# A change to a kernel

A Trainium2 kernel in raw Bass. Each change is traced through the code before it is run; then its result is given, and at the end why.

## The inputs

From the reference program:

~~~python
D_MODEL = 1024
BATCH = 1
SEQ = 256
DEPTH = 1
CHUNK = 64
D_MIX = D_MODEL
ATTN_HEADS = 8
ATTN_KV_HEADS = 2
HEAD_DIM = 64
ATTN_GROUP = ATTN_HEADS // ATTN_KV_HEADS
WINDOW = 128
WIN_CHUNKS = WINDOW // CHUNK
BAND = (WIN_CHUNKS + 1) * CHUNK
D_ATTN = ATTN_HEADS * HEAD_DIM
D_KV = ATTN_KV_HEADS * HEAD_DIM
POOL_WINDOWS = (2, 4, 8, 16)
POOL_GROUPS = len(POOL_WINDOWS)
D_POOL = D_MIX - D_ATTN
POOL_GROUP_DIM = D_POOL // POOL_GROUPS
D_IN = D_ATTN + 2 * D_KV + D_POOL
REL_BUCKETS = 32
REL_MAX_DIST = 128
PEER_KEYS = 128
PEER_EXPERTS = PEER_KEYS * PEER_KEYS
PEER_HEADS = 8
PEER_TOPK = 16
PEER_QDIM = 256
PEER_HALF = PEER_QDIM // 2
PEER_TOKEN_BLOCK = 128
EPS = 1e-6
NEG_INF = -1e30
N_HEADS = 8
HEAD_DIM_2 = D_MODEL // N_HEADS
ATTN_WIDTH = N_HEADS * HEAD_DIM_2
ROT_DIM = HEAD_DIM_2 // 4
ROPE_THETA = 500000.0
MOBA_BLOCK = 256
MOBA_TOPK = 3
Q_CHUNK = 32
LRU_WIDTH = D_MODEL
LRU_BLOCKS = 4
LRU_BLOCK_WIDTH = LRU_WIDTH // LRU_BLOCKS
CONV_WIDTH = 4
LRU_C = 8.0
def setup_inputs(seed=0):
    out = dict(first_inputs(seed))
    for name, value in second_inputs(seed + 1).items():
        if name != "x":
            out[name + "_2"] = value
    return out
def setup_inputs(seed=0):
    import zlib
    import numpy as np
    out = dict(_drawn_inputs(seed))
    spreads = {}
    factors = {'norm1_g': 3.441,
     'q_norm_g': 8.0,
     'k_norm_g': 8.0,
     'attn_sinks': 8.0,
     'pool_scale': 11.863,
     'norm2_g': 56.696,
     'b_rg_a_2': 64.0,
     'b_rg_i_2': 64.0,
     'rel_bias': 3.382,
     'attn_pre_norm_2': 6.232,
     'attn_post_norm_2': 32.027,
     'conv_b_2': 43.223,
     'mlp_pre_norm_2': 28.8,
     'mlp_post_norm_2': 33.855}
    for name, (base, spread) in spreads.items():
        noise = np.random.default_rng([zlib.crc32(name.encode()), seed]).standard_normal(out[name].shape)
        drawn = base * np.exp(spread * noise) if base else spread * noise
        out[name] = jnp.asarray(drawn.astype(out[name].dtype))
    for name, factor in factors.items():
        out[name] = (out[name] * factor).astype(out[name].dtype)
    return out
~~~

## The kernel

This version passes the check below. Parts that the changes do not touch are left out, as marked.

~~~python
import itertools
import math
from contextlib import ExitStack
import numpy as np
import concourse.bass as bass
from concourse import mybir
F32 = mybir.dt.float32
F32R = mybir.dt.float32r
U32 = mybir.dt.uint32
ALU = mybir.AluOpType
ACT = mybir.ActivationFunctionType
AX = mybir.AxisListType.X
P = 128
SEQ = 256
NT = SEQ // P
D = 1024
NC_ = D // P
EPS = 1e-6
NEG = -1e30
FLT_LOW = -3.0e38
HEADS = 8
KV = 2
HD = 64
QK_COLS = (HEADS + KV) * HD
CHUNK = 64
REL_LO = -(P + P - 1)
REL_N = 384
POOL_WINDOWS = (2, 4, 8, 16)
PH = 8
TOPK = 16
NKEYS = 128
SLOTS = NT * TOPK
TOPK_STAGES = 16
ROT = 32
HD2 = 128
RING = 4
SPLIT = 4
AHEAD = 3
QUERIES_FIRST = 2
LAST = 4
SLOTS_PER_QUERY = 8
LATE_FROM = 20
RESIDUAL_AT = 99
FIRST_QUERY_SLOTS = (12, 16)
GRING = 8
APART = 2
FIRST_LO_DVE = 2
W_Q, W_KV, W_P, W_OUT, W_PQ = 0, 4, 6, 10, 18
W_X2, W_QK2, W_G2, W_V2, W_GATES = 34, 42, 58, 66, 74
SPLIT_LATE = W_PQ + QUERIES_FIRST + 2
PRIOR = {13: 5, 14: 6, 15: 7, 16: 4, 17: 9, 18: 8, 19: 9, 20: 12, 21: 13, 22: 14, 23: 15, 24: 16}
OWN_HOME = (8, 9, 10, 11, 12, 114, 115)
W_BA, W_BL, W_OUT2, W_MLP, W_END = 90, 98, 106, 114, 178
HELD = range(W_X2 - 4, W_X2)
F_P, F_PQ, F_X2, F_QK2, F_RG, F_G2, F_GATES = 0, 2, 18, 26, 42, 58, 66
F_BA, F_BL, F_UP = 82, 90, 98
C_N1, C_PS, C_AP, C_CW, C_CB, C_BA, C_BI, C_LAM, C_MP, C_QG, C_N2, C_END = 0, 8, 12, 20, 52, 60, 68, 76, 84, 92, 94, 102
def turn_of(n):
    return n if n < HELD[0] else n - len(HELD)
def bc(ap, axis, n):
    a = ap.unsqueeze(axis)
    shape = list(a.shape)
    shape[axis] = n
    return a.broadcast_to(shape)
def topk_at(h, t):
    return (2 * h + t if h < 2 else h + 2) * TOPK_STAGES
def gates_at(h, t):
    return 2 * h + t + 1 if h < 2 else h + 3
def xn_at(k, t, half=1):
    return 1 + 2 * t + half if k == 1 else 5 if t == 0 else 6 + half
def p_at(b, t, hh=0):
    return 4 + t if b else 1 if t == 0 else 2 + hh
HALVES = [slice(0, 512), slice(512, 1024)]
PARTS = [(2, 1), (3, 0), (3, 1), (4, 0), (4, 1)]
def part_at(r, t):
    return 2 * PARTS.index((r, t))
def norm_at(r, t):
    return 2 * r + t
def build(nc, A, out):
    ctx = ExitStack()
    with ctx:
        def sb(name, shape, dt=F32):
            return ctx.enter_context(nc.sbuf_tensor(name, shape, dt))
        def sem(name):
            return ctx.enter_context(nc.semaphore(name))
        ps = ctx.enter_context(nc.psum_tensor("ps", [P, 8, 512], F32))
        def banks(b, n=1):
            return ps[:, b:b + n, :].rearrange("p b n -> p (b n)")
        ring = sb("ring", [P, RING, 1024])
        held = sb("held", [P, len(HELD), 1024])
        x = sb("x", [P, NT, D])
        xn = sb("xn", [P, NT, D])
        w_hl = sb("w_hl", [P, SPLIT, 2, NC_, P], F32R)
        extra_hl = sb("extra_hl", [P, 2, NC_, P], F32R)
        xT = sb("xT", [P, 2, NC_, SEQ], F32R)
        with nc.sbuf_tensor("arena", [P, 16384], F32) as arena:
            pass
        sb("arena_lower", [P, 8192])
        late_hl = sb("late_hl", [P, 2, 2, NC_, P], F32R)
        yT = sb("yT", [P, 2, NC_, SEQ], F32R)
        with nc.sbuf_tensor("arena2", [P, 6144], F32) as arena2:
            pass
        pq_hl = sb("pq_hl", [P, 2, 2, NC_, P], F32R)
        sb("arena2_upper", [P, 2048])
        bias = sb("bias", [P, HEADS, SEQ])
        causal = sb("causal", [P, SEQ])
        prob = sb("prob", [P, 3072])
        row_gain = sb("row_gain", [P, D])
        ident = sb("ident", [P, P])
        cols = sb("cols", [P, C_END])
        sinks = sb("sinks", [P, HEADS])
        rel_sb = sb("rel_sb", [32, HEADS])
        iota16 = sb("iota16", [P, TOPK])
        ssq = sb("ssq", [P, NT])
        part_ssq = sb("part_ssq", [P, NT])
        part_eps = sb("part_eps", [P, NT])
        half_ssq = sb("half_ssq", [P, NT])
        half_eps = sb("half_eps", [P, NT])
        mlp_eps = sb("mlp_eps", [P, NT])
        root_spare = sb("root_spare", [P, 1])
        eps_col = sb("eps_col", [P, 1])
        root = sb("root", [P, NT])
        rinv = sb("rinv", [P, NT])
        acts = sb("acts", [P, 2 * SLOTS])
        gel = sb("gel", [P, 2 * SLOTS])
        rden = sb("rden", [P, NT, HEADS])
        sp = sb("sp", [P, 8, 8])
        s8 = sb("s8", [P, 8])
        s8n = sb("s8n", [P, 8])
        def view(buf, at, *dims):
            n = math.prod(dims)
            names = " ".join(f"d{i}" for i in range(len(dims)))
            return buf[:, at:at + n].rearrange(
                f"p ({names}) -> p {names}", **{f"d{i}": v for i, v in enumerate(dims)})
        qk_ss, qk_root = acts[:, 0:20], acts[:, 20:40]
        qk_inv = view(acts, 40, 2, 10)
        qk_eps = acts[:, 60:62]
        new_ssq, new_mean = acts[:, 60:62], acts[:, 62:64]
        mx, negm, den, sinkm = (view(gel, 16 * i, NT, HEADS) for i in range(4))
        qn = view(arena, 0, NT, 5, P)
        qk_sq = view(arena, 1280, NT, QK_COLS)
        q_pool = view(arena, 2048, NT, 4, P)
        rel_tab = view(arena, 2560, REL_N)
        pp = view(arena, 3072, 4, SEQ)
        band = view(arena, 4096, 4, SEQ + P)
        pool_w = view(arena, 5632, 4, P)
        qT = view(arena, 6144, NT, 4, P)
        kT = view(arena, 7168, SEQ)
        v1 = view(arena, 7424, NT, KV, 2, HD)
        qpT = view(prob, 2048, 2, 2, SEQ)
        uv_ring = view(arena, 0, GRING, 2 * D)
        uv_at = (2, 1, 0, 3, 4, 5, 6, 7)
        q_rows = [view(arena, 3072, SEQ), view(prob, 2560, SEQ)]
        q0T = [view(arena, 3328, 2, P), qpT[:, 0, :, P:SEQ]]
        onehot = view(arena, 12288, REL_N)[0:32]
        projT = view(arena, 0, 48, SEQ)
        rg_w = view(arena, 12288, 4, 1024)
        v2 = xn
        sc_all = view(arena2, 0, PH, 4 * NKEYS)
        subk = view(arena2, 4096, 2 * PH, NKEYS)
        xc = view(arena2, 0, 8, SEQ)
        Rg = view(arena2, 2048, 8, SEQ)
        Ig = view(arena2, 4096, 8, SEQ)
# ... lines 164 to 167 left out
        a_sq = view(arena, 12288, 8, SEQ)
# ... lines 169 to 179 left out
        scw2 = view(bias_flat, 512, 4, NKEYS)
        cand = view(bias_flat, 1024, NT, 256)
        cand2 = view(bias_flat, 1536, NT, 256)
        diag = view(prob, 0, GRING, P)
        eq = view(prob, 1024, 4, TOPK, TOPK)
# ... lines 185 to 192 left out
        idx_all = sb("idx_all", [P, PH, SLOTS], U32)
# ... lines 194 to 205 left out
        w_ready = [sem(f"w_ready{i}") for i in range(RING)]
        held_ld = [sem(f"held_ld{i}") for i in range(len(HELD))]
        w_used, w_hi, w_lo, rgw_ld = map(sem, ("w_used", "w_hi", "w_lo", "rgw_ld"))
# ... lines 209 to 213 left out
        part_sq, gained_done, first_half_done = map(sem, ("part_sq", "gained_done", "first_half_done"))
        xn_done, tr_done, xT_act, xT_dve = map(sem, ("xn_done", "tr_done", "xT_act", "xT_dve"))
        rel_mm, rel_cp = sem("rel_mm"), sem("rel_cp")
        qksq_done, v1_done, qkms, qkroot, qkinv_s, qn_done = map(
            sem, ("qksq_done", "v1_done", "qkms", "qkroot", "qkinv_s", "qn_done"))
        rg_done, proj_evac, gated_evac = map(sem, ("rg_done", "proj_evac", "gated_evac"))
        qkT_done, qkT_evac = sem("qkT_done"), sem("qkT_evac")
        pool_mm, q_pool_done, band_mm, pool_evac, pool_lo = map(
            sem, ("pool_mm", "q_pool_done", "band_mm", "pool_evac", "pool_lo"))
        q0_mm, q0_rows, q0_turned, q0_evac = map(sem, ("q0_mm", "q0_rows", "q0_turned", "q0_evac"))
        sc0_done, sc0_evac, half_sq = map(sem, ("sc0_done", "sc0_evac", "half_sq"))
        s_done, s_evac, mx_step, negm_done, exp_done, den_step, p_done = map(
            sem, ("s_done", "s_evac", "mx_step", "negm_done", "exp_done", "den_step", "p_done"))
        pT_done, pT_evac, pv_done, aT_done, aT_lo = map(
            sem, ("pT_done", "pT_evac", "pv_done", "aT_done", "aT_lo"))
        mix_added = sem("mix_added")
        spx, spa = sem("spx"), sem("spa")
        sc_done, sc_evac = sem("sc_done"), sem("sc_evac")
        tk, half_decoded, first_index = sem("tk"), sem("half_decoded"), sem("first_index")
        ex_done, gates_done = sem("ex_done"), sem("gates_done")
        uv_ready = [sem(f"uv_ready{i}") for i in range(GRING)]
        v_apart = [sem(f"v_apart{i}") for i in range(APART)]
        dots_done, gel_done, w_done, diag_made, v_used = map(
            sem, ("dots_done", "gel_done", "w_done", "diag_made", "v_used"))
        x2_done = sem("x2_done")
        last_diag = sem("last_diag")
        v2_act, v2_dve = sem("v2_act"), sem("v2_dve")
        swap_ld = [sem(f"swap_ld{n}") for n in range(2)]
        rope_step, rope_done, g_evac = map(sem, ("rope_step", "rope_done", "g_evac"))
        conv_step, a_done, th_done, lru_step, sqrt_done, hl_done, hid_sq = map(
            sem, ("conv_step", "a_done", "th_done", "lru_step", "sqrt_done", "hl_done", "hid_sq"))
        hl_hi, hl_lo, hid_hi = sem("hl_hi"), sem("hl_lo"), sem("hid_hi")
        gt_step, merged_done, sums_done = sem("gt_step"), sem("merged_done"), sem("sums_done")
        post_step, hid_done = map(sem, ("post_step", "hid_done"))
        hid_main, hid_sum = sem("hid_main"), sem("hid_sum")
        def tr_banks(k, t):
            return banks(0 if k == 1 else 2 + 2 * t if k == 3 else 2 * t, 2)
        def small(k, t):
            at = 448 + 16 * k + 8 * t
            return banks(7)[:, at:at + HEADS]
        sink_top, row_top, esink = (lambda t: small(0, t)), (lambda t: small(1, t)), (lambda t: small(2, t))
        def turn_bank(b, g):
            return 4 + g % 2 if b else (0, 1, 2, 3, 6, 7)[g]
        def split_pair(n):
            if n in (W_P + 2, W_P + 3):
                return pq_hl[:, n - W_P - 2]
            if n in (W_PQ, W_PQ + 1):
                return pq_hl[:, n - W_PQ]
            if n in (W_OUT, W_OUT + 1):
                return late_hl[:, n - W_OUT]
            if n in (W_OUT + 2, W_PQ + 2) or n >= W_MLP and (n - W_MLP) % 16 == 0:
                return extra_hl
            if n >= W_MLP and (n - W_MLP) % 16 == 1:
                return pq_hl[:, 0]
            if n == W_OUT + 7:
                return xT[:, :, :, P:SEQ]
            return w_hl[:, n % SPLIT]
        def raw(n):
            at = held[:, n - HELD[0], :] if n in HELD else ring[:, turn_of(n) % RING, :]
            return at.rearrange("p (c n) -> p c n", n=P)
        def up_main(m):
            return banks(m % 4)[:, 0:SEQ]
        def up_rest(m):
            return banks(m % 4)[:, SEQ:2 * SEQ]
        def scores_of(h):
            return sc_all[:, h, :] if h else sc_head0
        def turn_cols(n, count):
            at = n % (2 * SLOTS)
            return slice(at, at + count)
        def uv_slot(n):
            return uv_ring[:, uv_at[n % GRING], :]
        def hold(eng, s, value):
            eng.wait_ge(s, value)
            eng.sem_inc(passed[eng.engine], 1)
        passed = {nc.gpsimd.engine: sem("passed_pool"), nc.vector.engine: sem("passed_dve")}
        block = ctx.enter_context(nc.Block())
        @block.sync
        def _(sp_):
            sp_.dma_start(x[:, 0, 0:512], A["x"][:, 0, 0:512]).then_inc(x_half, 16)
            sp_.dma_start(x[:, 0, 512:D], A["x"][:, 0, 512:D]).then_inc(x_ld[0], 16)
            sp_.dma_start(ring[:, 0, :], A["weights"][0]).then_inc(w_ready[0], 16)
            sp_.dma_start(x[:, 1, :], A["x"][:, 1, :]).then_inc(x_ld[1], 16)
            for n in range(1, RING):
                sp_.dma_start(ring[:, n, :], A["weights"][n]).then_inc(w_ready[n], 16)
            def next_weight(n):
                sp_.wait_ge(w_lo, n - RING + 1)
                sp_.dma_start(ring[:, n % RING, :], A["weights"][n]).then_inc(w_ready[n % RING], 16)
            sp_.dma_start(sinks[:], A["sinks"].broadcast_to([P, HEADS])).then_inc(sinks_ld, 16)
            sp_.wait_ge(rel_cp, 1)
            sp_.dma_start(rel_dram, rel_tab[0:HEADS, :]).then_inc(rel_st, 16)
            for n in range(RING, HELD[0]):
                next_weight(n)
                if n == W_PQ + 5:
                    for k, m in enumerate(HELD):
                        sp_.dma_start(held[:, k, :], A["weights"][m]).then_inc(held_ld[k], 16)
                if n == 10:
                    sp_.dma_start(pool_w[:], A["pool_w"]).then_inc(pool_ld, 16)
                    sp_.dma_start(band[:], A["band"]).then_inc(pool_ld, 16)
                if n == 12:
                    sp_.dma_start(row_gain[:], A["norm2_g"].broadcast_to([P, D])).then_inc(row_ld, 16)
                if n == 14:
                    sp_.dma_start(subk[:], A["subkeys"]).then_inc(subk_ld, 16)
            sp_.wait_ge(v_apart[APART - 1], 16)
            with sp_.Fori(0, (W_END - W_X2) // RING) as j:
                for s in range(RING):
                    n = W_X2 + s
                    sp_.wait_ge(w_lo, j * RING + (n - RING + 1))
                    at = turn_of(n) % RING
                    sp_.dma_start(ring[:, at, :], A["weights"][j * RING + n]).then_inc(w_ready[at], 16)
        @block.gpsimd
        def _(pool):
            pool.memset(ident[:], 0.0).then_inc(const_ready, 1)
            pool.memset(causal[:], 0.0).then_inc(const_ready, 1)
            pool.memset(root_spare[:], 0.0).then_inc(spare_set, 1)
            pool.memset(eps_col[:], EPS).then_inc(spare_set, 1)
            pool.iota(iota16[:], [[1, TOPK]], base=0, channel_multiplier=0,
                      allow_small_or_imprecise_dtypes=True).then_inc(const_ready, 1)
            pool.wait_ge(const_ready, 3)
            pool.affine_select(out=ident[:], in_=ident[:], compare_op=ALU.not_equal, fill=1.0, base=0,
                               pattern=[[-1, P]], channel_multiplier=1).then_inc(const_ready, 1)
            pool.affine_select(out=causal[:], in_=causal[:], compare_op=ALU.is_ge, fill=NEG, base=P,
                               pattern=[[-1, SEQ]], channel_multiplier=1).then_inc(const_ready, 1)
            def split_lo(n, i=None, step=8):
                if i is None:
                    pool.wait_ge(w_hi, n + 1)
                else:
                    hold(pool, w_hi, i * step + (n + 1))
                pair = split_pair(n)
                pool.tensor_tensor(pair[:, 1], raw(n), pair[:, 0].bitcast(F32), ALU.subtract).then_inc(w_lo, 1)
            pool.wait_ge(w_lo, FIRST_LO_DVE)
            for n in range(FIRST_LO_DVE, W_PQ + QUERIES_FIRST):
                split_lo(n)
            def gather(h, c):
                n = h * SLOTS + c
                if n >= GRING:
                    pool.wait_ge(v_used, n - GRING + 1)
                if n >= PH * SLOTS - APART:
                    pool.indirect_dma_start(uv_slot(n)[:, 0:D], None, A["peer_u"],
                                            bass.IndirectOffsetOnAxis(idx_all[:, h, c:c + 1], 0))\
                        .then_inc(uv_ready[n % GRING], 16)
                    return
                pool.indirect_dma_start(uv_slot(n), None, A["peer_uv"],
                                        bass.IndirectOffsetOnAxis(idx_all[:, h, c:c + 1], 0))\
                    .then_inc(uv_ready[n % GRING], 16)
            for h in range(PH):
                for c in range(SLOTS):
                    if h == 0 and c == 0:
                        pool.wait_ge(band_mm, 2)
                    if h == 0 and c == 0:
                        pool.wait_ge(first_index, 2)
                    elif h < 2 and (c == TOPK or c == (h == 0)):
                        pool.wait_ge(half_decoded, 9 * (2 * h + c // TOPK + 1))
                    elif h < 2 and c % (TOPK // 2) == 0:
                        pool.wait_ge(tk, topk_at(h, c // TOPK) + TOPK_STAGES)
                    elif c == 0:
                        pool.wait_ge(tk, topk_at(h, 0) + TOPK_STAGES)
                    if h == 0 and c == 2:
                        pool.wait_ge(pv_done, 4)
                    if h == 0 and c == 4:
                        pool.wait_ge(w_used, W_OUT + 2)
                    if h == 0 and c == 6:
                        pool.wait_ge(w_used, W_OUT + 8)
                    gather(h, c)
            for k in range(APART):
                c = SLOTS - APART + k
                pool.indirect_dma_start(uv_slot(PH * SLOTS - APART + k)[:, D:2 * D], None, A["peer_v"],
                                        bass.IndirectOffsetOnAxis(idx_all[:, PH - 1, c:c + 1], 0))\
                    .then_inc(v_apart[k], 16)
            pool.wait_ge(w_lo, W_X2)
            for n in range(W_X2, W_X2 + 8):
                split_lo(n)
            with pool.Fori(0, (W_MLP - W_X2) // 8 - 1) as i:
                for n in range(W_X2 + 8, W_X2 + 16):
                    split_lo(n, i)
            with pool.Fori(0, (W_END - W_MLP) // 16) as i:
                for n in range(W_MLP, W_MLP + 16):
                    split_lo(n, i, 16)
        @block.scalar
        def _(act):
            act.dma_start(cols[:], A["cols"]).then_inc(cols_ld, 16)
            act.dma_start(onehot[:], A["onehot"]).then_inc(cst_ld, 16)
            act.dma_start(rel_sb[:], A["rel_bias"]).then_inc(cst_ld, 16)
            def square_sum(t, src):
                act.activation(xn[:, t, :], src, ACT.Square, accum_out=ssq[:, t:t + 1]).then_inc(sq_done, 1)
            tables = itertools.count()
            def load_table(func):
                n = next(tables)
                if n:
                    act.wait_ge(table_asked, n)
                act.activation(root_spare[:], eps_col[:], func).then_inc(table_asked, 1)
            def load_root_table():
                load_table(ACT.Sqrt)
            def square_root(r, t):
                act.wait_ge(sq_done, norm_at(r, t) + 1)
                eps = eps_col[:]
                if r == 1:
                    act.wait_ge(half_sq, 2 * t + 2)
                    eps = half_eps[:, t:t + 1]
                if (r, t) in PARTS:
                    act.wait_ge(part_sq, part_at(r, t) + 2)
                    eps = part_eps[:, t:t + 1]
                act.activation(root[:, t:t + 1], ssq[:, t:t + 1], ACT.Sqrt, bias=eps,
                               scale=1.0 / D).then_inc(root_done, 1)
            def first_half_square(r, t, src):
                act.activation(xn[:, t, 0:512], src, ACT.Square, accum_out=part_ssq[:, t:t + 1]).then_inc(part_sq, 1)
                act.wait_ge(part_sq, part_at(r, t) + 1)
                act.activation(part_eps[:, t:t + 1], part_ssq[:, t:t + 1], ACT.Identity,
                               bias=mlp_eps[:, t:t + 1] if r == 4 else eps_col[:],
                               scale=1.0 / D).then_inc(part_sq, 1)
            def second_half_square(t, src):
                act.activation(xn[:, t, 512:D], src, ACT.Square, accum_out=ssq[:, t:t + 1]).then_inc(sq_done, 1)
            def split_hi(n, i=None, step=8):
                def at(value, scale):
                    return value if i is None else i * scale + value
                if n in HELD:
                    act.wait_ge(held_ld[n - HELD[0]], 16)
                else:
                    act.wait_ge(w_ready[turn_of(n) % RING], at(16 * (turn_of(n) // RING + 1), step // RING * 16))
                if n >= SPLIT and n not in OWN_HOME:
                    act.wait_ge(w_used, at(PRIOR.get(n, n - SPLIT) + 1, step))
                act.activation(split_pair(n)[:, 0], raw(n), ACT.Identity).then_inc(w_hi, 1)
            def evac_xT(k, t, gain, chunks=range(NC_)):
                for c in chunks:
                    if c % 4 == 0:
                        act.wait_ge(tr_done, 4 * k + 2 * t + c // 4 + 1)
                    i = act.activation(xT[:, 0, c, t * P:(t + 1) * P],
                                       tr_banks(k, t)[:, c * P:(c + 1) * P], ACT.Identity,
                                       scale=1.0 if gain is None else cols[:, gain + c:gain + c + 1])
                    if c % 4 == 3:
                        i.then_inc(xT_act, 1)
            def evac_proj(f, dst, func=ACT.Identity, bias=0.0):
                return act.activation(dst, banks(f % 2)[:, 0:SEQ], func, bias=bias)
            act.wait_ge(spare_set, 2)
            load_root_table()
            act.wait_ge(cols_ld, 16)
            evac_xT(0, 0, C_N1, range(0, 4))
            split_hi(0)
            evac_xT(0, 0, C_N1, range(4, NC_))
            evac_xT(0, 1, C_N1, range(0, 4))
            split_hi(1)
            evac_xT(0, 1, C_N1, range(4, NC_))
            split_hi(2)
            act.wait_ge(rel_st, 16)
            act.dma_start(bias[:], bass.AP(tensor=rel_dram.tensor, offset=1,
                                           ap=[[1, P], [REL_N, HEADS], [1, SEQ]])).then_inc(bias_ld, 16)
            split_hi(3)
            for t in range(NT):
                act.wait_ge(x_ld[t], 16)
                square_sum(t, x[:, t, :])
                square_root(0, t)
            act.wait_ge(root_done, norm_at(0, 1) + 1)
            act.activation(qk_eps, root[:], ACT.Square, scale=math.sqrt(EPS)).then_inc(qk_eps_done, 1)
            for n in range(4, W_P):
                split_hi(n)
            for n in range(W_P, W_P + 3):
                split_hi(n)
            act.wait_ge(w_used, W_KV + 2)
            for t in range(NT):
                act.activation(qk_sq[:, t, 0:512], banks(4 + t), ACT.Square).then_inc(qksq_done, 1)
                act.activation(qk_sq[:, t, 512:640], banks(6 + t)[:, 0:P], ACT.Square).then_inc(qksq_done, 1)
            for t in range(NT):
                act.wait_ge(inv_done, norm_at(0, t) + 1)
                for half in range(2):
                    i = act.activation(v1[:, t, :, half, :], banks(6 + t)[:, P:2 * P].rearrange("p (k d) -> p k d", d=HD),
                                       ACT.Identity, scale=rinv[:, t:t + 1])
                i.then_inc(v1_done, 1)
            split_hi(W_P + 3)
            act.wait_ge(qkms, 1)
            act.wait_ge(qk_eps_done, 1)
            for t in range(NT):
                act.activation(qk_root[:, 10 * t:10 * t + 10], qk_ss[:, 10 * t:10 * t + 10], ACT.Sqrt,
                               bias=qk_eps[:, t:t + 1], scale=1.0 / HD).then_inc(qkroot, 1)
            act.wait_ge(spx, 2)
# ... lines 487 to 532 left out
            def pool_rows_out(t):
                act.wait_ge(pool_mm, t + 1)
                act.activation(q_pool[:, t].rearrange("p a b -> p (a b)"), banks(7 if t else 1), ACT.Identity,
                               scale=rinv[:, t:t + 1]).then_inc(q_pool_done, 1)
            def pooled_out(t):
                act.wait_ge(band_mm, t + 1)
                for g in range(4):
                    act.activation(yT[:, 0, 4 + g, t * P:(t + 1) * P], banks(1 if t else 6)[:, g * P:(g + 1) * P], ACT.Identity,
                                   scale=cols[:, C_PS + g:C_PS + g + 1]).then_inc(pool_evac, 1)
            exponentials(0, 0, lambda: pool_features(2))
            pool_features(3)
            split_hi(W_OUT + 4)
            pool_rows_out(0)
            evac_probT(0, range(0, 1))
            pooled_out(0)
            split_hi(W_OUT + 5)
            for kv in range(KV):
                heads_out(0, kv)
            for n in range(W_OUT + 6, W_PQ + QUERIES_FIRST):
                split_hi(n)
            exponentials(0, 1)
            load_root_table()
            def mix_first_square(t):
                act.wait_ge(mix_added, 2 * t + 1)
                act.activation(xn[:, t, 0:512], x[:, t, 0:512], ACT.Square,
                               accum_out=half_ssq[:, t:t + 1]).then_inc(half_sq, 1)
                act.wait_ge(half_sq, 2 * t + 1)
                act.activation(half_eps[:, t:t + 1], half_ssq[:, t:t + 1], ACT.Identity, bias=eps_col[:],
                               scale=1.0 / D).then_inc(half_sq, 1)
            def mix_second_square(t):
                act.wait_ge(mix_added, 2 * t + 2)
                act.activation(xn[:, t, 512:D], x[:, t, 512:D], ACT.Square,
                               accum_out=ssq[:, t:t + 1]).then_inc(sq_done, 1)
                square_root(1, t)
            evac_xT(1, 0, C_N2)
            mix_first_square(0)
            mix_second_square(0)
            pool_rows_out(1)
            def query(m):
                act.wait_ge(w_used, W_PQ + m + 1)
                act.activation(qpT[:, m // 2 % 2, m % 2, :], banks((F_PQ + m) % 2)[:, 0:SEQ],
                               ACT.Identity).then_inc(proj_evac, 1)
            def first_queries(t):
                if t == 0:
                    act.wait_ge(q0_mm, 1)
                else:
                    act.wait_ge(w_used, W_PQ + 2)
                act.copy(q_rows[t], banks(6 * t)[:, 0:SEQ]).then_inc(q0_rows, 1)
            def turned_queries(t):
                act.wait_ge(q0_turned, t + 1)
                act.copy(q0T[t],
                         banks(6 * t + 1)[:, 0:SEQ].rearrange("p (m n) -> p m n", n=P)).then_inc(q0_evac, 1)
            def first_scores(t):
                act.wait_ge(sc0_done, t + 1)
                act.copy(sc_head0[:, t * SEQ:(t + 1) * SEQ], banks(6 * t)[:, SEQ:2 * SEQ]).then_inc(sc0_evac, 1)
            def scores_out(hh):
                act.wait_ge(sc_done, hh)
                act.activation(sc_all[:, hh, :], banks(6 + hh % 2), ACT.Identity).then_inc(sc_evac, 1)
            def gate_exps(h, tiles=range(NT)):
                act.wait_ge(tk, topk_at(h, tiles[0]) + 9)
                act.wait_ge(inv_done, norm_at(1, tiles[-1]) + 1)
                if h >= 2:
                    act.wait_ge(gates_done, gates_at(h - 2, 1))
                for t in tiles:
                    act.activation(ex[:, h % 2, t, :], best[:, t, :], ACT.Exp, bias=nbest[:, t:t + 1],
                                   scale=rinv[:, t:t + 1], accum_out=exs[:, h % 2, t:t + 1]).then_inc(ex_done, 1)
            def x2_square(t):
                if t == 0:
                    act.wait_ge(v_used, PH * SLOTS - TOPK)
                    act.activation(xn[:, 0, :], banks(2, 2), ACT.Square, accum_out=ssq[:, 0:1]).then_inc(sq_done, 1)
                else:
                    act.wait_ge(first_half_done, 1)
                    first_half_square(2, 1, banks(4))
                    act.wait_ge(v_used, PH * SLOTS)
                    second_half_square(1, banks(5))
            def weights(n, count, turn):
                act.wait_ge(dots_done, n + count)
                act.activation(gel[:, turn_cols(n, count)], acts[:, turn_cols(n, count)], ACT.Gelu).then_inc(gel_done, 1)
                if n >= PH * SLOTS - LAST:
                    return
                h, c = divmod(n, SLOTS)
                act.wait_ge(gates_done, gates_at(h, c // TOPK))
                act.wait_ge(gel_done, turn)
                for m in range(n, n + count):
                    act.activation(wts[:, turn_cols(m, 1)], gel[:, turn_cols(m, 1)], ACT.Identity,
                                   scale=gates[:, h % 2, m % SLOTS:m % SLOTS + 1]).then_inc(w_done, 1)
                for m in range(n, n + count):
                    act.wait_ge(w_done, m + 1)
                    if m >= GRING:
                        act.wait_ge(v_used, m - GRING + 1)
                    act.activation(diag[:, m % GRING, :], ident[:], ACT.Identity,
                                   scale=wts[:, turn_cols(m, 1)]).then_inc(diag_made, 1)
            def pair_weights(h, p):
                n = h * SLOTS + 2 * p
                if n < PH * SLOTS - LAST:
                    weights(n, 2, n // 2 + 1)
                    return
                weights(n, 1, 0)
                if n == PH * SLOTS - LAST:
                    evac_xT(2, 0, C_AP, range(4, 8))
                weights(n + 1, 1, 0)
            first_queries(0)
            turned_queries(0)
            first_scores(0)
            evac_probT(0, range(2, 6))
            pooled_out(1)
            for kv in range(KV):
                heads_out(1, kv)
            load_table(ACT.Exp)
            gate_exps(0, range(0, 1))
            load_table(ACT.Gelu)
            pair_weights(0, 0)
            evac_xT(1, 1, C_N2)
            pair_weights(0, 1)
            for n in range(W_PQ + QUERIES_FIRST, SPLIT_LATE):
# ... lines 648 to 660 left out
            for h in range(PH):
                for p in range(SLOTS // 2):
# ... lines 663 to 680 left out
                    if late >= 0 and step == 0 and m < 2 * PH - AHEAD:
                        split_hi(W_PQ + m + AHEAD)
# ... lines 683 to 688 left out
                    if h == PH - 1 and p == 0:
                        act.wait_ge(tk, topk_at(PH - 1, 0) + TOPK_STAGES)
                        act.dma_start(rope_cos, A["rope_cos"]).then_inc(cst_ld, 16)
                        act.dma_start(rope_sin, A["rope_sin"]).then_inc(cst_ld, 16)
# ... lines 693 to 700 left out
            split_hi(W_X2)
            evac_xT(2, 1, C_AP)
            for n in range(W_X2 + 1, W_X2 + AHEAD):
                split_hi(n)
            for m in range(8):
                split_hi(W_X2 + m + AHEAD)
                act.wait_ge(w_used, W_X2 + m + 1)
# ... lines 708 to 718 left out
            for m in range(16):
                split_hi(W_QK2 + m + AHEAD)
                if m == 0:
                    act.dma_start(rg_w, A["rg_weights"]).then_inc(rgw_ld, 16)
                if m == 4:
                    act.dma_start(row_gain[:], A["attn_post"].broadcast_to([P, D])).then_inc(row_ld, 16)
# ... lines 725 to 818 left out
            act.dma_start(row_gain[:], A["mlp_post"].broadcast_to([P, D])).then_inc(row_ld, 16)
# ... lines 820 to 846 left out
        def _(dve):
# ... lines 848 to 851 left out
            def normalised(t, src=None, with_gain=False):
                if with_gain:
                    for half in range(2):
                        at = slice(half * 512, (half + 1) * 512)
                        dve.scalar_tensor_tensor(out=xn[:, t, at], in0=x[:, t, at], scalar=rinv[:, t:t + 1],
                                                 in1=row_gain[:, at], op0=ALU.mult, op1=ALU.mult).then_inc(xn_done, 1)
# ... lines 858 to 860 left out
            def normalised_halves(t, src):
                for at in HALVES:
                    dve.tensor_scalar(xn[:, t, at], src[:, at], rinv[:, t:t + 1], None, ALU.mult).then_inc(xn_done, 1)
# ... lines 864 to 881 left out
            def weight_lo(n):
                if n:
                    dve.wait_ge(w_lo, n)
                dve.wait_ge(w_hi, n + 1)
                pair = split_pair(n)
                dve.tensor_tensor(pair[:, 1], raw(n), pair[:, 0].bitcast(F32), ALU.subtract).then_inc(w_lo, 1)
# ... lines 888 to 982 left out
            def pooled_lo(t):
                dve.wait_ge(pool_evac, 4 * t + 4)
                for g in range(4):
                    at = slice(t * P, (t + 1) * P)
                    dve.scalar_tensor_tensor(out=yT[:, 1, 4 + g, at], in0=banks(1 if t else 6)[:, g * P:(g + 1) * P],
                                             scalar=cols[:, C_PS + g:C_PS + g + 1], in1=yT[:, 0, 4 + g, at].bitcast(F32),
                                             op0=ALU.mult, op1=ALU.subtract).then_inc(pool_lo, 1)
            def heads_lo(t, kv):
# ... lines 991 to 993 left out
                for r in range(2):
                    rows = slice(r * HD, (r + 1) * HD)
                    at = (slice(2 * kv, 2 * kv + 2), slice(t * P, (t + 1) * P))
                    i = dve.tensor_tensor(yT[(rows, 1) + at], src[rows, :, r, :],
                                          yT[(rows, 0) + at].bitcast(F32), ALU.subtract)
                i.then_inc(aT_lo, 1)
            def mix_add(t, half):
# ... lines 1001 to 1004 left out
                at = slice(half * 512, (half + 1) * 512)
                dve.tensor_tensor(x[:, t, at], x[:, t, at], banks(4 + 2 * t + half), ALU.add).then_inc(mix_added, 1)
# ... lines 1007 to 1026 left out
            def decode(h, stage, tiles, ks):
# ... lines 1028 to 1044 left out
                return dve.scalar_tensor_tensor(out=idx_all[:, h, :].rearrange("p (t k) -> p t k", t=NT)[:, ts, ks],
# ... lines 1046 to 1101 left out
            def first_eight(h, t):
# ... lines 1103 to 1110 left out
                if h == 0 and t == 0:
                    dve.tensor_copy(posf[:, 0, :, 0:1], ixu[:, 0:2, 0:1]).then_inc(first_index, 1)
                    dve.wait_ge(first_index, 1)
                    dve.scalar_tensor_tensor(out=idx_all[:, 0, 0:1], in0=posf[:, 0, 0, 0:1], scalar=float(NKEYS),
# ... lines 1115 to 1153 left out
            def topk_steps(h, p):
                if h == 0 and p == 4:
                    weight_lo(W_PQ + QUERIES_FIRST)
                    first_eight(0, 1)
                elif h == 0 and 5 <= p < 9:
                    next_eight(0, 1, NEXT_STEPS[p - 5])
                    if p == 6:
                        weight_lo(W_PQ + QUERIES_FIRST + 1)
# ... lines 1162 to 1172 left out
            def late_query(h, p):
                late, step = divmod(h * SLOTS + 2 * p - LATE_FROM + 2, SLOTS_PER_QUERY)
                if step == 0 and 0 <= late < W_X2 - SPLIT_LATE:
# ... lines 1176 to 1330 left out
            def new_x(r, n, t):
                rstd(r, t)
                dve.wait_ge(gained_done, 4 * n + 2 * t + 2)
                for half, at in enumerate(HALVES):
                    dve.scalar_tensor_tensor(out=x[:, t, at], in0=banks(4 + 2 * t + half), scalar=rinv[:, t:t + 1],
                                             in1=x[:, t, at], op0=ALU.mult, op1=ALU.add).then_inc(post_step, 1)
# ... lines 1337 to 1363 left out
        def _(pe):
# ... lines 1365 to 1379 left out
            def weight(n, turn=None):
                pe.wait_ge(w_lo, n + 1 if turn is None else turn * 8 + (n + 1))
# ... lines 1382 to 1396 left out
            def up_product(m, n, at=slice(0, SEQ), chunks=range(NC_), fresh=lambda c: None):
                w = weight(n)
                both = banks(m % 4).rearrange("p (a n) -> p a n", a=2)
                for c in chunks:
                    fresh(c)
                    pe.matmul(both[:, :, at], w[:, 0, c, :], xT[:, :, c, at], start=c == 0, stop=False)
                    i = pe.matmul(both[:, 1, at], w[:, 1, c, :], xT[:, 0, c, at], start=False, stop=c == NC_ - 1)
                if c == NC_ - 1 and at.stop == SEQ:
# ... lines 1405 to 1429 left out
            def row_products_by_tile(weights, lhs, ready):
                for n, (w_at, chunk) in enumerate(weights):
                    ready(chunk)
                    w = weight(w_at)
                    for half in range(2):
                        i = row_half(w, lhs(chunk, 0), 0, half, False, n == len(weights) - 1)
                        if n == len(weights) - 1:
                            i.then_inc(sums_done, 1)
                for half in range(2):
                    for n, (w_at, chunk) in enumerate(weights):
                        i = row_half(weight(w_at), lhs(chunk, 1), 1, half, False, n == len(weights) - 1)
# ... lines 1441 to 1530 left out
            GROUPS = [(0, 0, 0), (0, 0, 1), (1, 0, 0), (1, 0, 1), (1, 1, 0), (1, 1, 1)]
            def prob_transposes(b, groups=range(6)):
                for g in groups:
                    t, kt, hh = GROUPS[g]
                    pe.wait_ge(p_done, p_at(b, t, hh))
                    if b and g >= 2:
                        pe.wait_ge(pT_evac, 6 * b + g - 1)
                    for n in range(4):
                        i = pe.transpose(banks(turn_bank(b, g))[:, n * P:(n + 1) * P],
                                         prob_view(t)[:, 4 * hh + n, kt * P:(kt + 1) * P], ident[:])
                    i.then_inc(pT_done, 1)
            def values(t, kv):
                for kt in range(t + 1):
                    g = GROUPS.index((t, kt, kv))
# ... lines 1545 to 1573 left out
            def first_queries(t):
                for c in range(NC_):
                    w = weight(W_PQ + c // 4)
# ... lines 1577 to 1617 left out
            def query_product(m):
                product(F_PQ + m, W_PQ + m, xTc, evacuated(F_PQ + m))
            def key_scores(m):
                hh, p = m // 2, m % 2
                pe.wait_ge(proj_evac, F_PQ + m + 1)
                if hh == 2 and p == 0:
                    pe.wait_ge(sc0_evac, 2)
                if hh >= 3 and p == 0:
                    pe.wait_ge(sc_evac, hh - 2)
                for t in range(NT):
                    j = pe.matmul(banks(6 + hh % 2)[:, (2 * t + p) * P:(2 * t + p + 1) * P],
                                  qpT[:, hh % 2, p, t * P:(t + 1) * P], subk[:, m, :], start=True, stop=True)
# ... lines 1630 to 1658 left out
            for n in range(6, PH * SLOTS):
# ... lines 1660 to 1662 left out
                if n in FIRST_QUERY_SLOTS:
                    query_product(QUERIES_FIRST + FIRST_QUERY_SLOTS.index(n))
# ... lines 1665 to 1681 left out
            for m in range(8):
                f = F_X2 + m
                product(f, W_X2 + m, fresh_xTc(2) if m == 0 else xTc,
# ... lines 1685 to 1691 left out
            for kind in range(2):
                for m in range(8):
# ... lines 1694 to 1697 left out
                    for ic in range(2):
                        at = (g % 2 * 4 + ic * 2 + jc) * P
                        i = pe.matmul(banks(f % 2)[:, 0:SEQ], w[:, at:at + P], xc[:, 2 * g + ic, :],
# ... lines 1701 to 1729 left out
            for n, b in enumerate((2, 3, 6, 7)):
                for h in (2 * n, 2 * n + 1):
                    for t in range(NT):
                        at = h % 2 * SEQ + t * P
                        for kt in range(t + 1):
                            g = GROUPS.index((t, kt, h // 4))
                            i = pe.matmul(banks(b)[:, at:at + P], v2[:, kt, h * P:(h + 1) * P],
# ... lines 1737 to 1791 left out
def kernel(**inputs):
# ... lines 1793 to 1829 left out
    at, to = np.arange(SEQ)[:, None], np.arange(SEQ)[None]
    band = np.stack([((at <= to) & (to - at < w)) / np.minimum(to + 1, w) - (at == to) for w in POOL_WINDOWS], axis=1)
    band = np.concatenate([band[:P], band[P:, :, P:]], axis=2)
    arrays = {
        "x": g["x"][0].reshape(NT, P, D).transpose(1, 0, 2),
        "weights": np.concatenate(stream),
# ... lines 1836 to 1852 left out
    assert arrays["weights"].shape[0] == W_END
# ... lines 1854 to 1864 left out
~~~

## The check

Each version is built for the chip and then run in the instruction-level simulator with its race detector on. The run must end, and the outputs must be finite and agree with the reference within bounds. A version can fail by a data race, a semaphore race, a deadlock, NaN or inf, wrong values, a read of memory that it has not written, or a refusal by the build. The simulator fills memory that was never written with NaN and refuses most reads of bytes that still belong to an earlier tile.

## Change 1, to the kernel above

~~~diff
--- before.py
+++ after.py
@@ -51,12 +51,14 @@
 PRIOR = {13: 5, 14: 6, 15: 7, 16: 4, 17: 9, 18: 8, 19: 9, 20: 12, 21: 13, 22: 14, 23: 15, 24: 16}
 OWN_HOME = (8, 9, 10, 11, 12, 114, 115)
 W_BA, W_BL, W_OUT2, W_MLP, W_END = 90, 98, 106, 114, 178
-HELD = range(W_X2 - 4, W_X2)
+HELD = (W_PQ + 6, W_PQ + 10, W_PQ + 11, *range(W_X2 - 4, W_X2))
 F_P, F_PQ, F_X2, F_QK2, F_RG, F_G2, F_GATES = 0, 2, 18, 26, 42, 58, 66
 F_BA, F_BL, F_UP = 82, 90, 98
 C_N1, C_PS, C_AP, C_CW, C_CB, C_BA, C_BI, C_LAM, C_MP, C_QG, C_N2, C_END = 0, 8, 12, 20, 52, 60, 68, 76, 84, 92, 94, 102
+HELD_IN_SCORES = {2: HELD[0], 4: HELD[1], 6: HELD[2]}
+IN_RING = [n for n in range(W_X2) if n not in HELD]
 def turn_of(n):
-    return n if n < HELD[0] else n - len(HELD)
+    return n - sum(m < n for m in HELD)
 def bc(ap, axis, n):
     a = ap.unsqueeze(axis)
     shape = list(a.shape)
@@ -87,7 +89,7 @@
         def banks(b, n=1):
             return ps[:, b:b + n, :].rearrange("p b n -> p (b n)")
         ring = sb("ring", [P, RING, 1024])
-        held = sb("held", [P, len(HELD), 1024])
+        held = sb("held", [P, 4, 1024])
         x = sb("x", [P, NT, D])
         xn = sb("xn", [P, NT, D])
         w_hl = sb("w_hl", [P, SPLIT, 2, NC_, P], F32R)
@@ -268,8 +270,11 @@
             if n == W_OUT + 7:
                 return xT[:, :, :, P:SEQ]
             return w_hl[:, n % SPLIT]
+        def held_home(n):
+            k = HELD.index(n)
+            return view(arena2, 1024 * (k + 1), 1024) if k < 3 else held[:, k - 3, :]
         def raw(n):
-            at = held[:, n - HELD[0], :] if n in HELD else ring[:, turn_of(n) % RING, :]
+            at = held_home(n) if n in HELD else ring[:, turn_of(n) % RING, :]
             return at.rearrange("p (c n) -> p c n", n=P)
         def up_main(m):
             return banks(m % 4)[:, 0:SEQ]
@@ -296,16 +301,18 @@
             for n in range(1, RING):
                 sp_.dma_start(ring[:, n, :], A["weights"][n]).then_inc(w_ready[n], 16)
             def next_weight(n):
-                sp_.wait_ge(w_lo, n - RING + 1)
-                sp_.dma_start(ring[:, n % RING, :], A["weights"][n]).then_inc(w_ready[n % RING], 16)
+                at = turn_of(n) % RING
+                sp_.wait_ge(w_lo, IN_RING[turn_of(n) - RING] + 1)
+                sp_.dma_start(ring[:, at, :], A["weights"][n]).then_inc(w_ready[at], 16)
             sp_.dma_start(sinks[:], A["sinks"].broadcast_to([P, HEADS])).then_inc(sinks_ld, 16)
             sp_.wait_ge(rel_cp, 1)
             sp_.dma_start(rel_dram, rel_tab[0:HEADS, :]).then_inc(rel_st, 16)
-            for n in range(RING, HELD[0]):
-                next_weight(n)
+            for n in range(RING, W_X2):
+                if n not in HELD:
+                    next_weight(n)
                 if n == W_PQ + 5:
                     for k, m in enumerate(HELD):
-                        sp_.dma_start(held[:, k, :], A["weights"][m]).then_inc(held_ld[k], 16)
+                        sp_.dma_start(held_home(m), A["weights"][m]).then_inc(held_ld[k], 16)
                 if n == 10:
                     sp_.dma_start(pool_w[:], A["pool_w"]).then_inc(pool_ld, 16)
                     sp_.dma_start(band[:], A["band"]).then_inc(pool_ld, 16)
@@ -426,7 +433,7 @@
                 def at(value, scale):
                     return value if i is None else i * scale + value
                 if n in HELD:
-                    act.wait_ge(held_ld[n - HELD[0]], 16)
+                    act.wait_ge(held_ld[HELD.index(n)], 16)
                 else:
                     act.wait_ge(w_ready[turn_of(n) % RING], at(16 * (turn_of(n) // RING + 1), step // RING * 16))
                 if n >= SPLIT and n not in OWN_HOME:
@@ -587,6 +594,8 @@
                 act.copy(sc_head0[:, t * SEQ:(t + 1) * SEQ], banks(6 * t)[:, SEQ:2 * SEQ]).then_inc(sc0_evac, 1)
             def scores_out(hh):
                 act.wait_ge(sc_done, hh)
+                if hh in HELD_IN_SCORES:
+                    act.wait_ge(w_lo, HELD_IN_SCORES[hh] + 1)
                 act.activation(sc_all[:, hh, :], banks(6 + hh % 2), ACT.Identity).then_inc(sc_evac, 1)
             def gate_exps(h, tiles=range(NT)):
                 act.wait_ge(tk, topk_at(h, tiles[0]) + 9)
~~~

### Trace

1. The diff, hunk by hunk.
 - Constants: `HELD` goes from (30, 31, 32, 33) to (24, 28, 29, 30, 31, 32, 33). New names are `HELD_IN_SCORES` = {2: 24, 4: 28, 6: 29} and `IN_RING` = 0..23, 25, 26, 27. `turn_of` now counts the held indices below n.
 - Buffer: `held` has an explicit 4 slots, the same size as before.
 - `held_home`: weights 24, 28 and 29 live in `arena2` at elements 1024, 2048 and 3072; 30 to 33 live in `held[:, 0..3]`. `raw` follows.
 - SP: `next_weight` uses turn and `IN_RING`; the loop skips held indices; the DMAs issued at n == 23 now go to `held_home(m)`, with `held_ld` grown to 7 semaphores.
 - ACT `split_hi`: the `held_ld` index comes from `HELD.index(n)`.
 - ACT `scores_out`: an extra wait on `w_lo` for heads 2, 4 and 6.

2. Ring turns. `turn_of(23)` = 23, `turn_of(25)` = 24, `turn_of(27)` = 26, `turn_of(34)` = 34 - 7 = 27.
 - First trip, n = 4: turn 4, slot 0, waits `w_lo` >= `IN_RING[0] + 1` = 1, so weight 0 has been read out.
 - n = 23: slot 3, `IN_RING[19]` = 19, waits `w_lo` >= 20.
 - n = 25: turn 24, slot 0, `IN_RING[20]` = 20, waits 21, and weight 20 is the slot's previous tenant (turn 20).
 - Last, n = 27: turn 26, slot 2, waits 23 for weight 22.
 All four agree with slot tenancy.

3. Does the `Fori` stream still free the right slot? For j = 0, n = 34 lands in slot 3, last held by weight 23, and waits `w_lo` >= 31. n = 35 lands in slot 0 after weight 25 and waits 32; n = 36 is in slot 1 after 26; n = 37 is in slot 2 after 27. For j = 1, n = 38's place is slot 3, and `w_lo` >= 35 covers weight 34. The last trip, j = 35, has the same offsets. On the reader's side, `split_hi(34)` waits `w_ready[3]` >= 16 * (27 // 4 + 1) = 112. Slot 3 was filled by turns 3, 7, 11, 15, 19, 23 and then 27, seven fills, which is 112. The counts match.

4. Which bytes are under the new homes? `arena2` is opened with `with nc.sbuf_tensor("arena2", [P, 6144], F32)` and closed at once. Then `pq_hl` of 2 * 2 * 8 * 128 = 4096 elements and `arena2_upper` of 2048 are allocated over the same 6144 elements. So `pq_hl[:, 0, 0]` is `arena2` 0..1024, `pq_hl[:, 0, 1]` is 1024..2048, `pq_hl[:, 1, 0]` is 2048..3072 and `pq_hl[:, 1, 1]` is 3072..4096. `subk` starts at 4096 and is untouched. The home of weight 24 is therefore the low half of pair 0; the homes of 28 and 29 are both halves of pair 1.

5. Who else uses those bytes before the scores do? `split_pair` says `if n in (W_PQ, W_PQ + 1): return pq_hl[:, n - W_PQ]`, so weight 18 is pair 0 and weight 19 is pair 1. Earlier, weights 8 and 9 used the same pairs. TensorE's `first_queries(t)` takes `w = weight(W_PQ + c // 4)` for c in 0..7, thus both 18 and 19, once for each t. `weight(n)` waits `pe.wait_ge(w_lo, n + 1)`: 19 for weight 18 and 20 for weight 19.

6. Is the held DMA ordered after those reads? SP's block is printed in full. Its waits before n == 23 are `rel_cp` and the `w_lo` waits of `next_weight`. At n = 23 the wait is `w_lo` >= 20, then the weight 23 load is issued, then the loop `for k, m in enumerate(HELD)` starts all seven DMAs with no wait between. `w_lo` reaches 20 through GpSimd's `split_lo(19)`, the very event that lets TensorE begin reading weight 19. So the same count releases both the reader of `pq_hl[:, 1]` and the DMAs that overwrite it.

7. Could an unseen consumer wait close it? The needed edge is from TensorE's last use of weights 18 and 19 to SP, which would be `w_used` >= 20 or something downstream of it. SP waits on no `w_used`, no `sc0_done` and no `proj_evac` before the DMAs. `w_lo` >= 20 cannot carry it either: weight 19's low part is made before TensorE may read it, and the count stands at exactly 20 then. ACT's `first_queries(1)` has `act.wait_ge(w_used, W_PQ + 2)`, but it signals nothing SP waits on. The edge is absent on the printed lines.

8. Are the writers of `pq_hl` ordered with the DMA? `split_hi(19)` on ACT precedes `w_hi` 20, GpSimd's subtraction waits it, and `w_lo` 20 follows, so write against write is ordered. Only the reads are exposed. The Trainium skill's SBUF page says engine and DMA ports are separate and do not contend, so no port lock would hold the DMA back.

9. `scores_out` after the change: for hh = 2 it writes `sc_all` 1024..1536 after `w_lo` >= 25, so weight 24's last raw read is over. hh = 3 follows on ACT. hh = 4 covers 2048..2560 after 29, and hh = 6 covers 3072..3584 after 30. These guard the later end of the homes. Head 1's scores at 512..1024 lie outside. Whether ACT has already issued `split_hi(24)` by then turns partly on left-out lines; with `AHEAD` = 3 the query m = 5 is accompanied by `split_hi(26)`, so a cycle is not indicated.

10. Weighing. Ring arithmetic, `held_ld` indexing and the later reuse by scores hold. The early end does not: DMAs of weights 24, 28 and 29 write `pq_hl` with no ordering edge to TensorE's reads of weights 18 and 19 from it. Wrong query values could follow, but the race detector should meet the unordered access first. The forecast is a data race on `pq_hl`/`arena2`.

Verdict before the run: it fails with a data race (chance of passing: 4 in 100).

### Result

The version read memory that it had not written, or went out of bounds.

~~~text
RuntimeError: Attempt to read data for sbuf tensor pq_hl (id: 18) accessed memory that's potentially conflicting with
  - arena2 (line 103, 
~~~

## Trying a fix

Steps 4 to 7 found it: the refused read is through `pq_hl`, and the other owner, `arena2`, fits the early held DMAs; the message is cut after "line 103, ". SP needs `w_used` >= `W_PQ + 2` = 20 before filling any `arena2` home, as ACT's `first_queries(1)` already waits.

~~~diff
--- before.py
+++ after.py
@@ -312,4 +312,5 @@
                     next_weight(n)
                 if n == W_PQ + 5:
+                    sp_.wait_ge(w_used, W_PQ + 2)
                     for k, m in enumerate(HELD):
                         sp_.dma_start(held_home(m), A["weights"][m]).then_inc(held_ld[k], 16)
~~~

`w_used` >= 20 likely marks the end of both tiles' reads of weights 18 and 19, and `w_lo` >= 20 already covers the writers. Weight 23 is requested before the wait, and weight 25 needs `w_lo` >= 21 anyway, so a deadlock through SP is unlikely. The risk left lies in the order of `split_hi(24)`, DVE's low parts and `scores_out(2)`, partly on left-out lines. No space or count changes. A pass is likely. Chance of passing: 82 in 100.

The patched version passed the check.

The run confirms that waiting for `w_used` >= 20 ends the refusal and brings no deadlock in the simulator; the patched version was not run on a chip. It cures the fault and keeps the new homes. That 20 covers both tiles' reads rests partly on left-out lines, as "likely" says. The wait also stands before the loads of weights 30 to 33, bound for `held`, and before the later ring loads, which need no such order.

## Why change 1 failed

A buffer reached under two names may be refilled only after the last read under the other name. Here `w_lo` counts low parts made, not reads by TensorE, and `w_lo` >= 20 does not cover those reads. Before the change all held loads went to `held`, a buffer of their own, and SP had no load into the bytes of `pq_hl`.

On a chip the code shows harm: TensorE would take raw weights 24, 28 and 29 as split halves (not run).

The trace in hindsight. The cause was reached in steps 4 to 7; the class was not. Step 10 says "the race detector should meet the unordered access first", without asking in what order the two accesses fall or what the simulator does when a read through `pq_hl` meets bytes owned by `arena2`. The check states that it refuses most reads of bytes that still belong to an earlier tile.

Step 6 stops at "the same count releases both the reader" and the DMAs. That count is only one of TensorE's needs. ACT issues `exponentials(0, 1)`, `load_root_table()` and `evac_xT(1, 0, C_N2)` after `split_hi(19)`, and `evac_xT(1, 1, C_N2)` only after `pair_weights(0, 0)`. SP, once `w_lo` is 20, has nothing left to wait for before the held loads. That order was printed and, though no wait of SP forces it, points to the overwrite preceding the read, which fits the ownership refusal. The other counts, for the ring, `held_ld` and the score ranges, hold on recounting, and the patched version passed with them unchanged.

To carry over. When a load is moved into an aliased buffer, list who still reads those bytes under the other name and check that the loader waits for the last such read. If the overwrite clearly comes first, the simulator's ownership refusal may come before a race report, as here.
